# A change to a kernel

A Trainium2 kernel in raw Bass. Each change is traced through the code before it is run; then its result is given, and at the end why.

## The inputs

From the reference program:

~~~python
D_MODEL = 1024
BATCH = 1
SEQ = 512
DEPTH = 2
CHUNK = 64
EPS = 1e-6
HEAD_DIM = 64
A_HEADS = 8
A_KV_HEADS = 2
A_WINDOW = 128
A_WIN_CHUNKS = A_WINDOW // CHUNK
A_WIDTH = A_HEADS * HEAD_DIM
N_BUCKETS = 32
MAX_DISTANCE = 128
R_HEADS = 4
R_QK_DIM = 64
R_V_DIM = 128
R_WIDTH = R_HEADS * R_V_DIM
S_HEADS = 8
S_HEAD_DIM = 64
S_D_INNER = S_HEADS * S_HEAD_DIM
S_STATE = 64
S_GROUPS = 2
S_CONV = 4
S_XBC = S_D_INNER + 2 * S_GROUPS * S_STATE
D_MIX = A_WIDTH + R_WIDTH + S_D_INNER
IN_SPLITS = (A_HEADS * HEAD_DIM, A_KV_HEADS * HEAD_DIM, A_KV_HEADS * HEAD_DIM,
             R_HEADS * R_QK_DIM, R_HEADS * R_QK_DIM, R_WIDTH, R_WIDTH,
             S_D_INNER, S_XBC, S_HEADS)
D_IN = sum(IN_SPLITS)
FFN_DIM = 2816
FFN_CONV = 3
kernel_name = 'hybrid_swa_retention_ssd_convffn'
_drawn_inputs = setup_inputs
def setup_inputs(seed: int = 0) -> dict:
    key = jax.random.key(seed)
    ks = jax.random.split(key, 20)
    f32 = jnp.float32
    def nrm(k, shape, s):
        return jax.random.normal(k, shape, f32) * s
    x = nrm(ks[0], (BATCH, SEQ, D_MODEL), 1.0)
    w_in = nrm(ks[1], (DEPTH, D_MODEL, D_IN), D_MODEL ** -0.5)
    w_out = nrm(ks[2], (DEPTH, D_MIX, D_MODEL), D_MIX ** -0.5)
    norm_mix_g = 1.0 + nrm(ks[3], (DEPTH, D_MODEL), 0.02)
    norm_ffn_g = 1.0 + nrm(ks[4], (DEPTH, D_MODEL), 0.02)
    final_norm_g = 1.0 + nrm(ks[5], (D_MODEL,), 0.02)
    rel_bias = nrm(ks[6], (N_BUCKETS, A_HEADS), 0.5)
    attn_sinks = nrm(ks[7], (DEPTH, A_HEADS), 0.5)
    ret_gn_g = 1.0 + nrm(ks[8], (DEPTH, R_WIDTH), 0.02)
    ssm_conv_w = nrm(ks[9], (DEPTH, S_CONV, S_XBC), S_CONV ** -0.5)
    ssm_conv_b = nrm(ks[10], (DEPTH, S_XBC), 0.01)
    dt0 = jnp.exp(jax.random.uniform(ks[11], (DEPTH, S_HEADS), f32, math.log(1e-3), math.log(1e-1)))
    ssm_dt_bias = dt0 + jnp.log(-jnp.expm1(-dt0))
    ssm_A_log = jnp.log(jax.random.uniform(ks[12], (DEPTH, S_HEADS), f32, 1.0, 16.0))
    ssm_D = 1.0 + nrm(ks[13], (DEPTH, S_HEADS), 0.1)
    ssm_norm_g = 1.0 + nrm(ks[14], (DEPTH, S_D_INNER), 0.02)
    ffn_w_up = nrm(ks[15], (DEPTH, D_MODEL, 2 * FFN_DIM), D_MODEL ** -0.5)
    ffn_conv_w = nrm(ks[16], (DEPTH, FFN_CONV, FFN_DIM), FFN_CONV ** -0.5)
    ffn_conv_b = nrm(ks[17], (DEPTH, FFN_DIM), 0.01)
    ffn_w_down = nrm(ks[18], (DEPTH, FFN_DIM, D_MODEL), FFN_DIM ** -0.5)
    return {'x': x, 'w_in': w_in, 'w_out': w_out, 'norm_mix_g': norm_mix_g,
            'norm_ffn_g': norm_ffn_g, 'final_norm_g': final_norm_g, 'rel_bias': rel_bias,
            'attn_sinks': attn_sinks, 'ret_gn_g': ret_gn_g, 'ssm_conv_w': ssm_conv_w,
            'ssm_conv_b': ssm_conv_b, 'ssm_dt_bias': ssm_dt_bias, 'ssm_A_log': ssm_A_log,
            'ssm_D': ssm_D, 'ssm_norm_g': ssm_norm_g, 'ffn_w_up': ffn_w_up,
            'ffn_conv_w': ffn_conv_w, 'ffn_conv_b': ffn_conv_b, 'ffn_w_down': ffn_w_down}
def setup_inputs(seed=0):
    import zlib
    import numpy as np
    out = dict(_drawn_inputs(seed))
    spreads = {}
    factors = {'norm_ffn_g': 2.763,
     'final_norm_g': 19.777,
     'attn_sinks': 184.208,
     'ret_gn_g': 5.254,
     'ssm_conv_b': 5.392,
     'ssm_norm_g': 3.806,
     'ffn_conv_b': 8.0,
     'rel_bias': 2.868}
    for name, (base, spread) in spreads.items():
        noise = np.random.default_rng([zlib.crc32(name.encode()), seed]).standard_normal(out[name].shape)
        drawn = base * np.exp(spread * noise) if base else spread * noise
        out[name] = __import__('jax').numpy.asarray(drawn.astype(out[name].dtype))
    for name, factor in factors.items():
        out[name] = (out[name] * factor).astype(out[name].dtype)
    return out
~~~

## The kernel

This version passes the check below. Parts that the changes do not touch are left out, as marked.

~~~python
import math
import concourse.bass as bass
from concourse import mybir
from contextlib import ExitStack
DEPTH = 2
D, S, P = 1024, 512, 128
KD = D // P
FFN = 2816
FT = FFN // P
HALVES = ((0, 12), (12, 10))
BLK = 128
NB = S // BLK
CH = 64
NCH = S // CH
EPS = 1e-6
NEG = -1e30
TINY = 1e-30
SLOTS = 4
POOL_SQUARES = 2
FIRST_LOADS = "x0 w0 x1 w1 x2 x3 w2 x4 x5 w3 x6 x7".split()
WARM = 6
U_CONV, U_K, U_V, U_Q, U_RK, U_RQ, U_RV = (0, 1, 2, 3, 5, 7), 4, 6, 8, 12, 14, 16
GROUP = 4
CONV_ORDER = (0, 1, 2, 5, 3, 7)
TOKEN_GROUPS = (U_RK, U_RV)
U_Z, U_RG = (20, 21, 22, 23), (24, 25, 26, 27)
N_IN = 28
U_OUT = N_IN
U_UP = [U_OUT + 24, 0]
U_DN = [U_UP[0] + 2 * HALVES[0][1], 0]
U_UP[1] = U_DN[0] + 8
U_DN[1] = U_UP[1] + 2 * HALVES[1][1]
N_UNITS = U_DN[1] + 8
N_EV = N_UNITS - 2
def unit_tiles():
    return [8] * N_IN + [4] * 24 + [8] * 24 + [12] * 8 + [8] * 20 + [10] * 8
def segments():
    units, unit_end = [None] * GROUP, [5, 6, 7, 11]
    pack_end = {0: 1, 1: 2, 2: 3, 3: 4, 4: 8, 5: 9, 6: 10, 7: 11}
    at, n = GROUP * KD, 11
    for u, tiles in enumerate(unit_tiles()[GROUP:], GROUP):
        if u in TOKEN_GROUPS:
            for k in range(SLOTS):
                pack_end[at // 4 + k] = n + 1 + k
                pack_end[at // 4 + SLOTS + k] = n + 8 + k
            units += [None] * GROUP
            unit_end += [n + 5, n + 6, n + 7, n + 11]
            at, n = at + GROUP * KD, n + 11
        if len(units) > u:
            continue
        runs, k = [], 0
        while k < tiles:
            m = min(4 - at % 4, tiles - k)
            n += 1
            runs.append((at // 4, at % 4, k, m))
            at, k = at + m, k + m
            pack_end[(at - 1) // 4] = n
        units.append(runs)
        unit_end.append(n)
    return units, unit_end, [pack_end[i] for i in range(at // 4)], n
SEGS, UNIT_END, PACK_END, N_SEGS = segments()
N_PACKS = len(PACK_END)
SEG0 = 5
SCHEDULE = (
    "G0 G1 G2 G3 H0 H1 NORM DT L0 U0 DX L1 U1 L2 L3 TT TK D4 U2 DTB D5 D6 DTC U3 CR D7 CX D8 CM BC TOL D9 SA0 D10 D11 SB0 SA1 "
    "GQ0 GQ1 GQ2 GQ3 SB1 SA2 LQ0 QE0 LQ1 QE1 LQ2 QE2 LQ3 QE3 SB2 SA3 GV0 GV1 AS0 GV2 GV3 SB3 AE0 AX0 "
    "LV0 VE0 LV1 VE1 LV2 VE2 AT0 AS1 LV3 AE1 VE3 D20 AX1 AV0 D21 ZM0 ZM1 AT1 AS2 AE2 D22 AX2 AV1 SN0 ZM2 "
    "D23 AT2 SX0 ZM3 AS3 AE3 D24 AX3 AV2 SN1 D25 SX1 D26 AT3 D27 AV3 "
    "RT0 D28 RA0 RT1 D29 RB0 RA1 RT2 D30 RQ0 RB1 RA2 RT3 D31 RQ1 RB2 RA3 D32 RQ2 RB3 D33 RQ3 D34 RN0 RM0 "
    "D35 RX0 D36 RL0 RX1 D37 RL1 D38 RX2 D39 RL2 RX3 D40 RL3 D41 D42 D43 D44 D45 D46 D47 D48 D49 D50 D51"
).split()
def step_of(name):
    head = name.rstrip("0123456789")
    return head, int(name[len(head):]) if len(name) > len(head) else 0
BANKS = {
    "NORM": (1,), "DT": (5,), "TK": (4,), "CM": (4, 5), "BC": (0, 2, 3), "SA": (0,), "SB": (1, 4, 5),
    "AS": (0, 1, 4), "AT": (2, 3), "AV": (5,), "SN": (4,),
    "RT": (0,), "RA": (1, 2), "RB": (3, 4, 5), "RN": (0, 1), "RM": (2, 3),
}
def banks_of(name):
    if name == "FNORM":
        return BANKS["NORM"]
    return BANKS[name] if name in BANKS else BANKS.get(step_of(name)[0], ())
def bank_uses():
    count, number = [0] * 6, {}
    for name in SCHEDULE + ["FNORM"]:
        head, idx = step_of(name)
        banks = banks_of(name)
        for i, b in enumerate(banks):
            if idx == NB - 1 and (head, b) in (("SB", 1), ("RB", 5)):
                continue
            number[(name, i)] = count[b]
            count[b] += 1
    return number, count
BANK_USE, BANK_TOTAL = bank_uses()
ACT_LINKS = 5
DVE_LINKS = 86
KB = 256
OFF = {}
def lay(name, at, size):
    OFF[name] = (at, at + size)
    return at + size
# ... lines 103 to 121 left out
ARENA = _a
# ... lines 123 to 142 left out
def build(nc, a, out):
    f32, f32r = mybir.dt.float32, mybir.dt.float32r
    ALU, ACT, AX = mybir.AluOpType, mybir.ActivationFunctionType, mybir.AxisListType
    with ExitStack() as ctx:
        def sb(name, shape, dt=f32):
            return ctx.enter_context(nc.sbuf_tensor(name, shape, dt))
        def sem(name):
            return ctx.enter_context(nc.semaphore(name))
# ... lines 151 to 158 left out
        rstd, ssq = sb("rstd", [P, S]), sb("ssq", [P, S])
        sq = sb("sq", [P, 2, S])
# ... lines 161 to 165 left out
        consts, par = pieces(c_all, CONSTS), pieces(p_all, PARAMS)
        ident, ones = (consts[n] for n in ("ident", "ones"))
# ... lines 168 to 171 left out
        bias = sb("bias", [P, 4, P])
# ... lines 173 to 175 left out
        scratch = nc.dram_tensor("rel_scratch", (8, 64 * 192), f32, kind="Internal").ap()
        cum_rows = nc.dram_tensor("cum_rows", (8, S), f32, kind="Internal").ap()
        exp_rows = nc.dram_tensor("exp_rows", (8, S), f32, kind="Internal").ap()
        def ar(name, *dims):
            lo, hi = OFF[name]
            v = arena[:, lo:hi]
            if len(dims) == 1:
                return v.rearrange("p (a b) -> p a b", a=dims[0])
            if len(dims) == 2:
                return v.rearrange("p (a b c) -> p a b c", a=dims[0], b=dims[1])
            return v
# ... lines 187 to 206 left out
        yt = arena[:, 0:KD * S].rearrange("p (o s) -> p o s", o=KD)
        dense = [ctx.enter_context(nc.psum_tensor(f"dense{i}", [P, 512], f32)) for i in range(2)]
        M = [ctx.enter_context(nc.psum_tensor(f"mix{i}", [P, 512], f32)) for i in range(6)]
        raw_loaded = [sem(f"raw_loaded{i}") for i in range(SLOTS)]
        hi_ready, lo_ready = sem("w_hi_ready"), sem("w_lo_ready")
        run_done = sem("run_done")
        evac, group_evac = sem("unit_evacuated"), sem("group_unit_evacuated")
        m_ready = [sem(f"mix{i}_ready") for i in range(6)]
        m_free = [sem(f"mix{i}_free") for i in range(6)]
# ... lines 216 to 221 left out
        sq_ready, ssq_added, rstd_ready = sem("sq_ready"), sem("ssq_added"), sem("rstd_ready")
        pool_sq_ready = sem("pool_sq_ready")
        dchain, achain = sem("vector_chain"), sem("scalar_chain")
# ... lines 225 to 229 left out
        cbm_done = sem("cbm_done")
        cs_done, h_done = sem("cs_done"), sem("h_state_done")
        z_silu, yg_done, z_sq, z_sum = sem("z_silu"), sem("yg_done"), sem("z_sq"), sem("z_summed")
        grs, gn_done, s_hi, s_lo = sem("group_rs"), sem("group_normed"), sem("ssd_hi"), sem("ssd_lo")
        lg_in, lg_exp, p_done = sem("lg_in"), sem("lg_exp"), sem("p_done")
        a_hi, a_lo = sem("att_hi"), sem("att_lo")
        rot_done = sem("rot_done")
        qd_done, y_sum = sem("qd_done"), sem("ssd_y_summed")
        g_silu, r_sq, r_rs, rn_done = sem("g_silu"), sem("r_sq"), sem("r_rs"), sem("rn_done")
        r_sqh, r_sql = sem("r_sq_hi"), sem("r_sq_lo")
        r_hi, r_lo = sem("ret_hi"), sem("ret_lo")
        f_scaled, f_conv, f_silu = sem("f_scaled"), sem("f_conv"), sem("f_silu")
        f_prod, f_hi, f_lo = sem("f_prod"), sem("f_hi"), sem("f_lo")
        relt_mm, relt_ready, rel_written = sem("relt_mm"), sem("relt_ready"), sem("rel_written")
        bias_loaded, setup_done = sem("bias_loaded"), sem("setup_done")
        y_ready, stored = sem("y_ready"), sem("stored")
        g_loaded, late_loaded, zeroed = sem("g_loaded"), sem("late_consts_loaded"), sem("zeroed")
        root_ready = sem("root_ready")
        block = ctx.enter_context(nc.Block())
        def bank(b, parts):
            return M[b][:, :].rearrange("p (a c) -> p a c", a=parts)
        def ready(name, i, l):
            return l * BANK_TOTAL[banks_of(name)[i]] + BANK_USE[(name, i)] + 1
        @block.sync
        def _(sp):
            sp.dma_start(x[:, 0, :], a["xT"][0]).then_inc(x_loaded[0], 16)
            sp.dma_start(p_all[:, 0:G_COLS], a["params"][:, 0:G_COLS]).then_inc(g_loaded, 16)
            for i in range(1, KD):
                sp.dma_start(x[:, i, :], a["xT"][i]).then_inc(x_loaded[i], 16)
            sp.dma_start(wdt_raw[:, :], a["wdt"]).then_inc(wdt_loaded, 16)
            sp.dma_start(c_all[:, 0:EARLY], a["consts"][:, 0:EARLY]).then_inc(c_loaded, 16)
            def spread_bias():
                sp.wait_ge(relt_ready, 1)
                sp.dma_start(scratch.rearrange("h (q r) -> h q r", r=192)[:, :, 0:191],
                             relt.unsqueeze(1).broadcast_to([8, CH, 191])).then_inc(rel_written, 16)
            def biases():
                sp.wait_ge(rel_written, 16)
                for h in range(8):
                    t, hh = h // 2, h % 2
                    shear = scratch[h:h + 1, 63:63 + CH * 191].rearrange("o (q r) -> (o q) r", r=191)
                    sp.dma_start(bias[64 * hh:64 * hh + 64, t, :], shear[:, 0:P]).then_inc(bias_loaded, 16)
            for l in range(DEPTH):
                def weights(g0, g1):
                    with sp.Fori(g0, g1) as i:
                        for s in range(SLOTS):
                            sp.wait_ge(lo_ready, i * SLOTS + (l * N_PACKS + SLOTS + s + 1))
                            sp.dma_start(w_raw[:, s, :], a["w"][i * SLOTS + (l * N_PACKS + SLOTS + s)])\
                                .then_inc(raw_loaded[s], 16)
                def spread(n):
                    c = slice(BLK * n, BLK * n + BLK)
                    sp.dma_start(lms[:, n % 2].rearrange("p g j s -> p (g j) s"),
                                 cum_rows[:, c].unsqueeze(0).broadcast_to([P, 8, BLK])).then_inc(bc_loaded[n % 2], 16)
                    if n:
                        for g in range(2):
                            sp.dma_start(css[64 * g:64 * g + 64, n % 2],
                                         exp_rows[4 * g:4 * g + 4, c].unsqueeze(0).broadcast_to([64, 4, BLK]))\
                                .then_inc(ec_loaded[n % 2], 16)
                weights(0, 1)
                if l == 0:
                    sp.dma_start(c_all[:, EARLY:], a["consts"][:, EARLY:]).then_inc(late_loaded, 16)
                    spread_bias()
                weights(1, 2)
                if l == 0:
                    biases()
                weights(2, 5)
                sp.wait_ge(rows_done, l + 1)
                sp.wait_ge(m_free[5], ready("CM", 1, l) + 1)
                for i, rows in enumerate((cum_rows, exp_rows)):
                    for b in range(NB):
                        sp.dma_start(rows[:, BLK * b:BLK * b + BLK], crows[32 * b:32 * b + 8, i, :])\
                            .then_inc(cum_written, 16)
                sp.wait_ge(cum_written, (l + 1) * (16 * 2 * NB))
                spread(0)
                spread(1)
                weights(5, 7)
                sp.wait_ge(m_ready[4], ready("SB0", 1, l))
                sp.wait_ge(m_ready[5], ready("SB0", 2, l))
                spread(2)
                weights(7, 8)
                sp.wait_ge(m_ready[4], ready("SB1", 1, l))
                sp.wait_ge(m_ready[5], ready("SB1", 2, l))
                spread(3)
                weights(8, N_PACKS // SLOTS)
            for o in range(KD):
                sp.wait_ge(y_ready, o + 1)
                sp.dma_start(out[o], yt[:, o, :]).then_inc(stored, 16)
            sp.wait_ge(stored, 16 * KD)
        @block.gpsimd
        def _(pool):
            nc.gpsimd.memset(m_hi[:, 0, :].bitcast(f32), 0.0).then_inc(zeroed, 1)
            nc.gpsimd.memset(tok[:, :], 0.0).then_inc(lo_ready, SLOTS)
            def low(s, pack):
                pool.wait_ge(hi_ready, pack + 1)
                nc.gpsimd.tensor_tensor(w_lo[:, s, :], w_raw[:, s, :], w_hi[:, s, :].bitcast(f32),
                                        ALU.subtract).then_inc(lo_ready, 1)
            for o in range(POOL_SQUARES):
                pool.wait_ge(x_loaded[o], 16)
                nc.gpsimd.tensor_tensor(ssq[:, :] if o == 0 else sq[:, o % 2, :], x[:, o, :], x[:, o, :],
                                        ALU.mult).then_inc(pool_sq_ready, 1)
                low(o, o)
            for s in range(POOL_SQUARES, SLOTS):
                low(s, s)
            def lows(l, g0, g1):
                with pool.Fori(g0, g1) as i:
                    for s in range(SLOTS):
                        low(s, l * N_PACKS + s + i * SLOTS)
            nc.gpsimd.memset(wdt_g[:, :, :], 0.0).then_inc(wdt_zero, 1)
            pool.wait_ge(g_loaded, 16)
            pool.wait_ge(wdt_loaded, 16)
            pool.wait_ge(wdt_zero, 1)
            with pool.Fori(0, DEPTH) as l:
                nc.gpsimd.tensor_tensor(wdt_g[:, :, 0:8],
                                        wdt_raw[:, bass.ds(l * 64, 64)].rearrange("p (k h) -> p k h", h=8),
                                        par["g"][:, bass.ds(l * 2 * KD, KD)].unsqueeze(2).broadcast_to([P, KD, 8]),
                                        ALU.mult).then_inc(wdt_ready, 1)
                at = 1
                for n in range(2):
                    g = (SEGS[U_Z[2 * n + 1] + 2][-1][0] + 1) // SLOTS
                    lows(l, at, g)
                    at = g
                    pool.wait_ge(z_sq, l * 4 + 2 * n + 2)
                    nc.gpsimd.tensor_tensor(sq[:, 0, :], sq[:, 0, :], sq[:, 1, :], ALU.add).then_inc(z_sum, 1)
                lows(l, at, N_PACKS // SLOTS)
                with pool.If(l < DEPTH - 1):
                    for s in range(SLOTS):
                        low(s, l * N_PACKS + (N_PACKS + s))
        @block.scalar
        def _(act):
            links = [0]
            base = [0]
            def link(ins):
                links[0] += 1
                ins.then_inc(achain, 1)
                act.wait_ge(achain, base[0] + links[0])
            def high_tile(e, o):
                nc.scalar.activation(h_hi[:, o, :], x[:, o, :], ACT.Copy,
                                     scale=gcol(e, o)).then_inc(h_hi_ready, 1)
            def square_tile(e, o):
                if o >= 3:
                    act.wait_ge(ssq_added, e * 7 + o - 2)
                dst = ssq[:, :] if o == 0 else sq[:, o % 2, :]
                nc.scalar.activation(dst, x[:, o, :], ACT.Square).then_inc(sq_ready, 1)
            def norm_tile(e, o, l_evac):
                act.wait_ge(evac, l_evac)
                high_tile(e, o)
                square_tile(e, o)
            def rms(e, name, l):
                act.wait_ge(m_ready[1], ready(name, 0, l))
                nc.scalar.activation(rstd[:, :], M[1][:, :], ACT.Ln, scale=1.0 / D,
                                     bias=par["eps"][:, 0:1]).then_inc(m_free[1], 1)
                act.wait_ge(m_free[1], ready(name, 0, l) + 1)
                nc.scalar.activation(rstd[:, :], rstd[:, :], ACT.Exp, scale=-0.5).then_inc(rstd_ready, 1)
            def gcol(e, o):
                return par["g"][:, bass.ds(e * KD + o, 1)]
            act.dma_start(w_raw[:, 0, :], a["w"][0]).then_inc(raw_loaded[0], 16)
# ... lines 385 to 390 left out
            def first_square(o):
                if o >= KD - 2:
                    act.wait_ge(ssq_added, 1)
                dst = sq[:, o % 2, :] if o >= KD - 2 else sq0[:, o, :]
                nc.scalar.activation(dst, x[:, o, :], ACT.Square).then_inc(sq_ready, 1)
            for name in FIRST_LOADS:
                i = int(name[1:])
# ... lines 398 to 400 left out
                else:
                    act.wait_ge(raw_loaded[i], 16)
                    nc.scalar.activation(w_hi[:, i, :], w_raw[:, i, :], ACT.Copy).then_inc(hi_ready, 1)
                if i >= POOL_SQUARES and name[0] == "x":
                    first_square(i)
            act.wait_ge(p_loaded, 16)
            with act.Fori(0, DEPTH) as l:
# ... lines 408 to 410 left out
                def hi_pack(slot, group, free):
                    act.wait_ge(raw_loaded[slot], (l * (N_PACKS // SLOTS) + group + 1) * 16)
                    act.wait_ge(run_done, l * N_SEGS + (SEG0 + free))
                    nc.scalar.activation(w_hi[:, slot, :], w_raw[:, slot, :], ACT.Copy).then_inc(hi_ready, 1)
                def hi_to(last):
                    while packs[0] <= last:
                        p = packs[0]
                        hi_pack(p % SLOTS, p // SLOTS, PACK_END[p - SLOTS])
                        packs[0] += 1
                def conv_silu(n):
                    t = U_CONV.index(n)
                    dst = bcT[:, t, :] if t < 2 else xs[:, t - 2, :]
                    act.wait_ge(conv_summed, l * 6 + CONV_ORDER.index(n) + 1)
                    nc.scalar.activation(dst, dst, ACT.Silu).then_inc(conv_done, 1)
                def split_from(dst, src, done):
                    nc.scalar.activation(dst, src, ACT.Copy).then_inc(done, 1)
                for name in SCHEDULE:
                    step, n = step_of(name)
                    if step == "NORM":
                        act.wait_ge(m_ready[1], ready(name, 0, l))
                        nc.scalar.activation(rstd[:, :], M[1][:, :], ACT.Sqrt, scale=1.0 / D,
                                             bias=par["eps"][:, 0:1]).then_inc(m_free[1], 1)
                        nc.scalar.preload_act_table(ACT.Silu)
                    elif step == "G":
# ... lines 435 to 512 left out
                    elif step == "AS":
                        act.wait_ge(m_ready[4], ready(name, 2, l))
                        nc.scalar.activation(vwin[:, n % 2, :, :], M[4][:, 0:2 * P].rearrange(
                            "p (c d) -> p c d", c=2), ACT.Copy).then_inc(m_free[4], 1)
                    elif step == "AE":
                        act.wait_ge(lg_in, l * 4 + n + 1)
                        link(nc.scalar.activation(sk[:, :], sk[:, :], ACT.Exp))
                        nc.scalar.activation(lg, lg, ACT.Exp).then_inc(lg_exp, 1)
                    elif step == "AT":
                        for c in range(2):
                            act.wait_ge(m_ready[2 + c], ready(name, c, l))
                            nc.scalar.activation(pt[:, c, :], M[2 + c][:, :], ACT.Copy).then_inc(m_free[2 + c], 1)
                    elif step == "AV":
                        b = banks_of(name)[0]
# ... lines 527 to 530 left out
                    elif step == "RT":
                        act.wait_ge(m_ready[0], ready(name, 0, l))
                        nc.scalar.activation(qkt[:, n % 2], bank(0, 4), ACT.Copy).then_inc(m_free[0], 1)
                    elif step == "RB":
                        for j in range(2):
                            act.wait_ge(m_ready[3 + j], ready(name, j, l))
                            dst = ar("ry", 2, 2)[:, :, j, BLK * n:BLK * n + BLK]
                            nc.scalar.activation(dst, M[3 + j][:, 0:2 * P].rearrange("p (t s) -> p t s", t=2),
                                                 ACT.Copy).then_inc(m_free[3 + j], 1)
                        c = slice(BLK * n, BLK * n + BLK)
                        for j in range(2):
                            act.wait_ge(m_free[3 + j], ready(name, j, l) + 1)
                        nc.scalar.activation(rsq[:, :, c], ry[:, :, c], ACT.Square).then_inc(r_sq, 1)
                        act.wait_ge(r_sq, l * NB + n + 1)
                        nc.scalar.activation(m_hi[:, 8:12, c], rsq[:, :, c], ACT.Copy).then_inc(r_sqh, 1)
                    elif step == "RM":
                        where = [("RN0", 0), ("RN0", 1), ("RM0", 0), ("RM0", 1)]
                        for t, (name, i) in enumerate(where):
                            act.wait_ge(m_ready[t], ready(name, i, l))
                            nc.scalar.activation(rs4[t], M[t][:, :], ACT.Ln, scale=1.0 / P,
                                                 bias=par["eps"][:, 0:1]).then_inc(m_free[t], 1)
                        hi_to(packs[0] + 1)
                        for t, (name, i) in enumerate(where):
                            act.wait_ge(m_free[t], ready(name, i, l) + 1)
                            nc.scalar.activation(rs4[t], rs4[t], ACT.Exp, scale=-0.5).then_inc(r_rs, 1)
                    elif step == "RX":
                        act.wait_ge(rn_done, l * 4 + n + 1)
                        split_from(m_hi[:, 8 + n, :], ry[:, n, :], r_hi)
                for half, (g0, ng) in enumerate(HALVES):
# ... lines 560 to 565 left out
                    with act.Fori(0, ng) as i:
                        fi = l * FT + g0 + i
                        for s in (0, 1):
                            hi_pack(s, p0 // SLOTS + 1 + i, e0 + i * 4 + s + 1)
                        act.wait_ge(evac, l * N_EV + (U_UP[half] + 1) + i * 2)
                        nc.scalar.activation(fy, fpad[:, 2:2 + S], ACT.Identity,
                                             scale=par["fconv"][:, bass.ds(fi * 4 + 2, 1)],
                                             bias=par["fconv"][:, bass.ds(fi * 4 + 3, 1)])\
                            .then_inc(f_scaled, 1)
                        act.wait_ge(f_conv, fi + 1)
                        nc.scalar.activation(fs, fy, ACT.Silu).then_inc(f_silu, 1)
                        for s in (2, 3):
                            hi_pack(s, p0 // SLOTS + 1 + i, e0 + i * 4 + s + 1)
                        act.wait_ge(f_prod, fi + 1)
                        nc.scalar.activation(m_hi[:, bass.ds(i, 1), :], fg.unsqueeze(1), ACT.Copy)\
                            .then_inc(f_hi, 1)
                    packs[0] = p0 + 4 * ng + 4
                    for n in range(U_DN[half], U_DN[half] + 8):
                        hi_to(SEGS[n][-1][0] + 2)
                        if half == 1 and n < U_DN[1] + KD - 1:
                            norm_tile(l * 2 + 2, n - U_DN[1], l * N_EV + n + 1)
                act.wait_ge(evac, l * N_EV + (N_UNITS - 1) + 1)
                square_tile(l * 2 + 2, KD - 1)
                with act.If(l < DEPTH - 1):
                    high_tile(l * 2 + 2, KD - 1)
                    hi_to(N_PACKS + SLOTS - 1)
                assert links[0] == ACT_LINKS, links
            rms(4, "NORM", DEPTH)
        @block.vector
        def _(dve):
            V = nc.vector
            links = [0]
            base = [0]
            def link(ins):
                links[0] += 1
                ins.then_inc(dchain, 1)
                dve.wait_ge(dchain, base[0] + links[0])
            def gcol(e, o):
                return par["g"][:, bass.ds(e * KD + o, 1)]
            for i in (1, 2, 3, 5):
                V.memset(rstd[:, i:i + 1], 0.0).then_inc(m_free[i], 1)
            V.memset(rstd[:, 8:9], 0.0).then_inc(run_done, SEG0)
            V.memset(rstd[:, 6:7], 0.0).then_inc(evac, 2)
            V.memset(rstd[:, 7:8], 0.0).then_inc(sq_ready, POOL_SQUARES)
            for i in range(2):
                link(V.memset(pad[:, i, 0:3], 0.0))
            dve.wait_ge(g_loaded, 16)
            def low_tile(e, o):
                dve.wait_ge(h_hi_ready, e * 8 + o + 1)
                V.scalar_tensor_tensor(h_lo[:, o, :], x[:, o, :], gcol(e, o), h_hi[:, o, :].bitcast(f32),
                                       ALU.mult, ALU.subtract).then_inc(h_lo_ready, 1)
            def sum_tile(e, o):
                dve.wait_ge(sq_ready, e * 8 + o + 1)
                if o > 1:
                    dve.wait_ge(ssq_added, e * 7 + o - 1)
                V.tensor_tensor(ssq[:, :], ssq[:, :], sq[:, o % 2, :], ALU.add).then_inc(ssq_added, 1)
            def norm_tile(e, o):
                low_tile(e, o)
                if o:
                    sum_tile(e, o)
            def first_sum(o):
                if o < POOL_SQUARES:
                    dve.wait_ge(pool_sq_ready, o + 1)
                dve.wait_ge(sq_ready, o + 1)
                if o > 1:
                    dve.wait_ge(ssq_added, o - 1)
                src = sq[:, o % 2, :] if o < POOL_SQUARES or o >= KD - 2 else sq0[:, o, :]
                V.tensor_tensor(ssq[:, :] if o == KD - 1 else M[0][:, :],
                                ssq[:, :] if o == 1 else M[0][:, :], src, ALU.add).then_inc(ssq_added, 1)
            for o in range(KD):
                low_tile(0, o)
# ... lines 637 to 643 left out
            for o in (KD - 2, KD - 1):
                first_sum(o)
            dve.wait_ge(ssq_added, KD - 1)
            V.memset(vmean[:, 0:1], 0.0).then_inc(m_free[0], 1)
            dve.wait_ge(c_loaded, 16 * N_CONST_LOADS)
            link(V.tensor_copy(ones_r[:, :], ones[:, :]))
            dve.wait_ge(p_loaded, 16)
            with dve.Fori(0, DEPTH) as l:
                base[0] = l * DVE_LINKS
                links[0] = 3
                def lo_from(dst, src, hi, done):
                    V.tensor_tensor(dst, src, hi.bitcast(f32), ALU.subtract).then_inc(done, 1)
# ... lines 656 to 672 left out
                for name in SCHEDULE:
# ... lines 674 to 764 left out
                        def heads(t, at):
                            return t[:, at:at + 8].unsqueeze(2).broadcast_to([P, 8, 64])
# ... lines 767 to 885 left out
                    elif step == "VE":
# ... lines 887 to 892 left out
                        V.scalar_tensor_tensor(vtok[:, n], src, rstdc[:, n:n + 1],
                                               vmean[:, :].unsqueeze(2).broadcast_to([P, 4, P]),
                                               ALU.mult, ALU.subtract).then_inc(evac, 1)
                    elif step == "RA":
                        dec = consts["decin"][:, :].rearrange("p (t j s) -> p t j s", t=2, j=2)
# ... lines 898 to 938 left out
                for half, (g0, ng) in enumerate(HALVES):
                    k0 = links[0]
                    e0 = UNIT_END[U_UP[half] - 1]
                    with dve.Fori(0, ng) as i:
                        fi = l * FT + g0 + i
                        if half == 0:
                            dve.wait_ge(rstd_ready, l * 2 + 2)
                        dve.wait_ge(run_done, l * N_SEGS + (SEG0 + e0 + 2) + i * 4)
                        V.tensor_tensor(fpad[:, 2:2 + S], dense[0][:, :], rstd[:, :], ALU.mult).then_inc(evac, 1)
                        dve.wait_ge(evac, l * N_EV + (U_UP[half] + 1) + i * 2)
                        dve.wait_ge(f_scaled, fi + 1)
                        ins = V.scalar_tensor_tensor(fy, fpad[:, 1:1 + S], par["fconv"][:, bass.ds(fi * 4 + 1, 1)],
                                                     fy, ALU.mult, ALU.add)
                        ins.then_inc(dchain, 1)
                        dve.wait_ge(dchain, base[0] + (k0 + 1) + i)
                        V.scalar_tensor_tensor(fy, fpad[:, 0:S], par["fconv"][:, bass.ds(fi * 4, 1)],
                                               fy, ALU.mult, ALU.add).then_inc(f_conv, 1)
                        dve.wait_ge(run_done, l * N_SEGS + (SEG0 + e0 + 4) + i * 4)
                        V.tensor_tensor(fb, dense[1][:, :], rstd[:, :], ALU.mult).then_inc(evac, 1)
                        dve.wait_ge(evac, l * N_EV + (U_UP[half] + 2) + i * 2)
                        dve.wait_ge(f_silu, fi + 1)
                        V.tensor_tensor(fg, fs, fb, ALU.mult).then_inc(f_prod, 1)
                        dve.wait_ge(f_prod, fi + 1)
                        dve.wait_ge(f_hi, fi + 1)
                        V.tensor_tensor(m_lo[:, bass.ds(i, 1), :], fg.unsqueeze(1),
                                        m_hi[:, bass.ds(i, 1), :].bitcast(f32), ALU.subtract).then_inc(f_lo, 1)
                    links[0] = k0 + ng
                    for n in range(U_DN[half], U_DN[half] + 8):
                        o = n - U_DN[half]
                        dve.wait_ge(run_done, l * N_SEGS + (SEG0 + UNIT_END[n]))
                        V.tensor_tensor(x[:, o, :], dense[n % 2][:, :], x[:, o, :], ALU.add).then_inc(evac, 1)
                        if half == 1 and o:
                            low_tile(l * 2 + 2, o - 1)
                        if half == 1 and 1 < o < KD - 1:
                            sum_tile(l * 2 + 2, o - 1)
                with dve.If(l < DEPTH - 1):
                    low_tile(l * 2 + 2, KD - 1)
                    for o in (KD - 2, KD - 1):
                        sum_tile(l * 2 + 2, o)
                assert links[0] == 3 + DVE_LINKS, links
            dve.wait_ge(rstd_ready, 2 * DEPTH + 1)
            for o in range(KD):
                V.scalar_tensor_tensor(yt[:, o, :], x[:, o, :], par["g"][:, 2 * DEPTH * KD + o:2 * DEPTH * KD + o + 1],
                                       rstd[:, :], ALU.mult, ALU.mult).then_inc(y_ready, 1)
        @block.tensor
        def _(pe):
            T = nc.tensor
            def mm(dst, lhsT, rhs, start=True, stop=True):
                return T.matmul(dst, lhsT, rhs, start=start, stop=stop)
            pe.wait_ge(zeroed, 1)
            for _ in range(WARM):
                mm(M[5][:, :], m_hi[:, 0, 0:P], m_hi[:, 0, :])
            pe.wait_ge(rel_loaded, 16)
            mm(M[4][0:8, 0:191], relw, relh).then_inc(relt_mm, 1)
            def last_run(d, run, src_hi, src_lo, wait_for_tile):
                slot, pack, t0, k0, m = run
                pe.wait_ge(hi_ready, pack + 1)
                hi = [w_hi[:, slot, P * (t0 + j):P * (t0 + j) + P] for j in range(m)]
                lo = [w_lo[:, slot, P * (t0 + j):P * (t0 + j) + P] for j in range(m)]
                for j in range(m - 1):
                    wait_for_tile(k0 + j)
                    mm(d, hi[j], src_hi(k0 + j), start=k0 + j == 0, stop=False)
# ... lines 1001 to 1006 left out
                mm(d, lo[-1], src_hi(k0 + m - 1), start=False, stop=False)
                mm(d, hi[-1], src_lo(k0 + m - 1), start=False, stop=True).then_inc(run_done, 1)
            def unit(bankno, number, runs, src_hi, src_lo, wait_for_tile=None):
                pe.wait_ge(evac, number + 1)
                d = dense[bankno][:, :]
                last = runs[-1][3] + runs[-1][4] - 1
                for slot, pack, t0, k0, m in runs:
                    if wait_for_tile is not None and k0 + m - 1 == last and m > 1:
                        last_run(d, runs[-1], src_hi, src_lo, wait_for_tile)
                        continue
                    pe.wait_ge(hi_ready, pack + 1)
                    for j in range(m):
                        w = w_hi[:, slot, P * (t0 + j):P * (t0 + j) + P]
                        k = k0 + j
                        if wait_for_tile is not None:
                            wait_for_tile(k)
                        mm(d, w, src_hi(k), start=k == 0, stop=False)
                        mm(d, w, src_lo(k), start=False, stop=False)
                    pe.wait_ge(lo_ready, pack + 1 + SLOTS)
                    for j in range(m):
                        k = k0 + j
                        ins = mm(d, w_lo[:, slot, P * (t0 + j):P * (t0 + j) + P], src_hi(k),
                                 start=False, stop=k == last)
                    ins.then_inc(run_done, 1)
            def h_tile(event):
                def wait(k):
                    pe.wait_ge(h_hi_ready, event * 8 + k + 1)
                    pe.wait_ge(h_lo_ready, event * 8 + k + 1)
                return wait
            h_src = (lambda k: h_hi[:, k, :], lambda k: h_lo[:, k, :])
            def m_src(t0):
                return (lambda k: m_hi[:, t0 + k, :], lambda k: m_lo[:, t0 + k, :])
            def norm(e, name, l):
                pe.wait_ge(c_loaded, 16 * N_CONST_LOADS)
                pe.wait_ge(ssq_added, e * 7 + 7)
                take(name, 0, l)
                mm(M[1][:, :], ones[:, :], ssq[:, :]).then_inc(m_ready[1], 1)
            def take(name, i, l):
                pe.wait_ge(m_free[banks_of(name)[i]], ready(name, i, l))
            with pe.Fori(0, DEPTH) as l:
                def dense_unit(n, src, wait_for_tile=None):
                    runs = [(p % SLOTS, l * N_PACKS + p, t0, k0, m) for p, t0, k0, m in SEGS[n]]
                    unit(n % 2, l * N_EV + n - 2, runs, *src, wait_for_tile)
                token_banks = (M[2], M[3], dense[0], dense[1])
                group_banks = (dense[0], dense[1], M[2], M[3])
                def group_mm(u, k, low, start=False, stop=False):
                    w = (w_lo if low else w_hi)[:, k % SLOTS, P * u:P * u + P]
                    d = group_banks[u][:, :]
                    ins = mm(d, w, h_hi[:, k, :], start, stop)
                    return ins if low else mm(d, w, h_lo[:, k, :], False, False)
# ... lines 1057 to 1069 left out
                def group_pack(k):
                    if k == 0:
                        first_pack()
                    else:
                        h_tile(l * 2)(k)
                        pe.wait_ge(hi_ready, l * N_PACKS + k + 1)
                        for u in range(GROUP):
                            group_mm(u, k, False)
                    pe.wait_ge(lo_ready, l * N_PACKS + k + 1 + SLOTS)
                    for u in range(GROUP):
                        ins = group_mm(u, k, True)
                    ins.then_inc(run_done, 1)
                def group_high(u):
                    for k in range(SLOTS, KD):
                        h_tile(l * 2)(k)
                        pe.wait_ge(hi_ready, l * N_PACKS + k + 1)
                        group_mm(u, k, False)
                def group_low(u):
                    for k in range(SLOTS, KD):
                        pe.wait_ge(lo_ready, l * N_PACKS + k + 1 + SLOTS)
                        ins = group_mm(u, k, True, stop=k == KD - 1)
                    ins.then_inc(run_done, 1)
                def group_last(u):
                    for k in range(SLOTS, KD):
                        group_mm(u, k, False)
                        group_mm(u, k, True, stop=k == KD - 1).then_inc(run_done, 1)
                def token_mm(t, k, low, start=False, stop=False):
                    w = (w_lo if low else w_hi)[:, k % SLOTS, :]
                    c = slice(BLK * t, BLK * t + BLK)
                    d = token_banks[t][:, :]
                    ins = mm(d, h_hi[:, k, c], w, start, stop)
                    return ins if low else mm(d, h_lo[:, k, c], w, False, False)
                def token_pack(u, k):
                    pe.wait_ge(hi_ready, l * N_PACKS + 2 * u + k + 1)
                    for t in range(NB):
                        if k == 0 and u == U_RK and t < 2:
                            take("AT0", t, l)
                        elif k == 0:
                            pe.wait_ge(evac, l * N_EV + u + t + 1 - GROUP)
                        token_mm(t, k, False, start=k == 0)
                    pe.wait_ge(lo_ready, l * N_PACKS + 2 * u + k + 1 + SLOTS)
                    for t in range(NB):
                        ins = token_mm(t, k, True)
                    ins.then_inc(run_done, 1)
# ... lines 1114 to 1126 left out
                def ret_tile(k):
                    pe.wait_ge(r_lo, l * 4 + k + 1)
                for name in SCHEDULE:
# ... lines 1130 to 1297 left out
                    elif step == "RB":
                        pe.wait_ge(qd_done, l * NB + n + 1)
                        pe.wait_ge(evac, l * N_EV + U_RV + NB)
                        for j in range(2):
                            take(name, j, l)
# ... lines 1303 to 1324 left out
                    elif step in ("RN", "RM"):
                        for j in range(2):
# ... lines 1327 to 1329 left out
                            mm(M[t][:, :], ones_r[:, :], m_hi[:, 8 + t, :], True, False)
                            mm(M[t][:, :], ones_r[:, :], m_lo[:, 8 + t, :], False, True).then_inc(m_ready[t], 1)
                for half, (g0, ng) in enumerate(HALVES):
                    p0 = SEGS[U_UP[half]][0][0]
                    def up(u, i):
                        runs = [(2 * u + s, l * N_PACKS + (p0 + 2 * u + s) + i * 4, 0, 4 * s, 4) for s in range(2)]
                        unit(u, l * N_EV + (U_UP[half] - 2 + u) + i * 2, runs, *h_src,
                             h_tile(l * 2 + 1) if half == 0 and u == 0 else None)
                    def g_tile(k):
                        if k in (0, ng - 1):
                            pe.wait_ge(f_lo, l * FT + (g0 + ng - 1 + (k > 0)))
                    with pe.Fori(0, ng) as i:
                        if half == 0:
                            up(0, i)
                            with pe.If(i < 1):
                                norm(l * 2 + 1, "FNORM", l)
                            up(1, i)
                        else:
                            up(0, i)
                            up(1, i)
                    for n in range(U_DN[half], U_DN[half] + 8):
                        dense_unit(n, m_src(0), g_tile if n == U_DN[half] else None)
            take("NORM", 0, DEPTH)
            pe.wait_ge(ssq_added, DEPTH * 14 + KD - 3)
            mm(M[1][:, :], ones[:, :], ssq[:, :], True, False)
            for o in (KD - 2, KD - 1):
                pe.wait_ge(sq_ready, DEPTH * 16 + o + 1)
                ins = mm(M[1][:, :], ones[:, :], sq[:, o % 2, :], False, o == KD - 1)
            ins.then_inc(m_ready[1], 1)
CONSTS = {"ident": P, "ones": P, "sel": 8, "causal": P, "cos": 64 * NB, "sin": 64 * NB,
          "decin": 4 * P, "qdec": 2 * P, "kdec": 4, "gch": 2}
PARAMS = {"g": (2 * DEPTH + 1) * KD, "sconv": DEPTH * 30, "sng": DEPTH * 4, "gng": DEPTH * 4,
          "fconv": DEPTH * FT * 4, "D": DEPTH * 4, "sinks": DEPTH * 4, "dtb": DEPTH * 8, "alog": DEPTH * 8, "eps": 1}
N_CONST_LOADS = 1
G_COLS = PARAMS["g"]
EARLY = sum(CONSTS[n] for n in ("ident", "ones", "sel", "causal"))
def pieces(tile, widths):
    at, views = 0, {}
    for n, w in widths.items():
        views[n] = tile[:, at:at + w]
        at += w
    return views
def constants():
    import numpy as np
    f = np.float32
    c = {"ident": np.eye(P, dtype=f), "ones": np.ones((P, P), f)}
    i = np.arange(P)
    c["sel"] = (i[:, None] % 32 == np.arange(8)[None, :]).astype(f)
# ... lines 1378 to 1380 left out
    ang = np.tile(ang.astype(np.float64), (2, 1)).reshape(64, NB, P).transpose(2, 1, 0)
# ... lines 1382 to 1386 left out
    scale = 64 ** -0.5
# ... lines 1388 to 1417 left out
    def unit(w, out_cols):
        tiles.extend(w[P * k:P * k + P][:, out_cols] for k in range(w.shape[0] // P))
# ... lines 1420 to 1438 left out
    tiles.extend(np.zeros((P, P), np.float32) for _ in range(4 * SLOTS))
    t = np.stack(tiles).reshape(-1, 4, P, P)
    return np.ascontiguousarray(t.transpose(0, 2, 1, 3)).reshape(-1, P, 512)
def lay_out(i):
    import numpy as np
    def arr(n):
        return np.asarray(i[n])
    def by_feature(v):
        return np.ascontiguousarray(v.reshape(v.shape[0], -1, P).transpose(2, 0, 1)).reshape(P, -1)
# ... lines 1448 to 1466 left out
    for n, v in (("dtb", "ssm_dt_bias"), ("alog", "ssm_A_log")):
        p[n] = np.tile(arr(v).reshape(1, -1), (P, 1))
# ... lines 1469 to 1471 left out
def kernel(**inputs):
# ... lines 1473 to 1478 left out
    a = {n: nc.dram_tensor("in_" + n, v.shape, f32, kind="ExternalInput").ap() for n, v in arrays.items()}
    out = nc.dram_tensor("out_y", (KD, P, S), f32, kind="ExternalOutput").ap()
# ... lines 1481 to 1485 left out
~~~

## The check

Each version is built for the chip and then run in the instruction-level simulator with its race detector on. The run must end, and the outputs must be finite and agree with the reference within bounds. A version can fail by a data race, a semaphore race, a deadlock, NaN or inf, wrong values, a read of memory that it has not written, or a refusal by the build. The simulator fills memory that was never written with NaN and refuses most reads of bytes that still belong to an earlier tile. The race detector takes semaphore waits and drains, with what follows from them, as order. Queue order serves between TensorE's matmuls and transposes, except in the row-tile case below; on another engine it does not order a compute instruction's write after an earlier compute instruction's read, whatever the distance. It also counts as data races, when nothing orders them, two engines on one PSUM bank and 32-partition quadrant, reads included; two matmuls from different row tiles of one tiling mode into one bank and quadrant; and two Pool instructions in which different Q7 cores both read or both write the same 16 partitions, the cores being counted from each operand's start partition. A wait on an engine's compute instruction covers its earlier compute instructions. Most reads of SBUF or PSUM bytes last written under another tensor's name are refused, padding included.

## Change 1, to the kernel above

~~~diff
--- before.py
+++ after.py
@@ -61,6 +61,8 @@
 SEGS, UNIT_END, PACK_END, N_SEGS = segments()
 N_PACKS = len(PACK_END)
 SEG0 = 5
+POOL_TILES = (4, 5)
+OUT_ORDER = (0, 1, 4, 2, 3, 5, 6, 7)
 SCHEDULE = (
     "G0 G1 G2 G3 H0 H1 NORM DT L0 U0 DX L1 U1 L2 L3 TT TK D4 U2 DTB D5 D6 DTC U3 CR D7 CX D8 CM BC TOL D9 SA0 D10 D11 SB0 SA1 "
     "GQ0 GQ1 GQ2 GQ3 SB1 SA2 LQ0 QE0 LQ1 QE1 LQ2 QE2 LQ3 QE3 SB2 SA3 GV0 GV1 AS0 GV2 GV3 SB3 AE0 AX0 "
@@ -245,6 +247,9 @@
         y_ready, stored = sem("y_ready"), sem("stored")
         g_loaded, late_loaded, zeroed = sem("g_loaded"), sem("late_consts_loaded"), sem("zeroed")
         root_ready = sem("root_ready")
+        total_ready, last_root, inverse_ready = sem("total_ready"), sem("last_root"), sem("inverse_ready")
+        rstd_spread, scaled_ready, pool_y = sem("rstd_spread"), sem("scaled_ready"), sem("pool_y_ready")
+        total, inverse = sb("total", [P, NB]), sb("inverse", [P, NB])
         block = ctx.enter_context(nc.Block())
         def bank(b, parts):
             return M[b][:, :].rearrange("p (a c) -> p a c", a=parts)
@@ -310,8 +315,11 @@
                 sp.wait_ge(m_ready[5], ready("SB1", 2, l))
                 spread(3)
                 weights(8, N_PACKS // SLOTS)
-            for o in range(KD):
-                sp.wait_ge(y_ready, o + 1)
+            for o in OUT_ORDER:
+                if o in POOL_TILES:
+                    sp.wait_ge(pool_y, POOL_TILES.index(o) + 1)
+                else:
+                    sp.wait_ge(y_ready, o + 1 - sum(t < o for t in POOL_TILES))
                 sp.dma_start(out[o], yt[:, o, :]).then_inc(stored, 16)
             sp.wait_ge(stored, 16 * KD)
         @block.gpsimd
@@ -353,6 +361,10 @@
                 with pool.If(l < DEPTH - 1):
                     for s in range(SLOTS):
                         low(s, l * N_PACKS + (N_PACKS + s))
+            pool.wait_ge(rstd_spread, 1)
+            for i, o in enumerate(POOL_TILES):
+                pool.wait_ge(scaled_ready, i + 1)
+                nc.gpsimd.tensor_tensor(yt[:, o, :], yt[:, o, :], rstd[:, :], ALU.mult).then_inc(pool_y, 1)
         @block.scalar
         def _(act):
             links = [0]
@@ -584,13 +596,23 @@
                         hi_to(SEGS[n][-1][0] + 2)
                         if half == 1 and n < U_DN[1] + KD - 1:
                             norm_tile(l * 2 + 2, n - U_DN[1], l * N_EV + n + 1)
-                act.wait_ge(evac, l * N_EV + (N_UNITS - 1) + 1)
-                square_tile(l * 2 + 2, KD - 1)
                 with act.If(l < DEPTH - 1):
+                    act.wait_ge(evac, l * N_EV + (N_UNITS - 1) + 1)
+                    square_tile(l * 2 + 2, KD - 1)
                     high_tile(l * 2 + 2, KD - 1)
                     hi_to(N_PACKS + SLOTS - 1)
                 assert links[0] == ACT_LINKS, links
-            rms(4, "NORM", DEPTH)
+            nc.scalar.preload_act_table(ACT.Sqrt)
+            for o in POOL_TILES:
+                nc.scalar.activation(yt[:, o, :], x[:, o, :], ACT.Copy, scale=gcol(2 * DEPTH, o))\
+                    .then_inc(scaled_ready, 1)
+            act.wait_ge(evac, DEPTH * N_EV + 2)
+            square_tile(2 * DEPTH, KD - 1)
+            act.wait_ge(total_ready, 1)
+            nc.scalar.activation(total[:, :], total[:, :], ACT.Sqrt, scale=1.0 / D,
+                                 bias=par["eps"][:, 0:1]).then_inc(last_root, 1)
+            act.wait_ge(m_ready[2], DEPTH * BANK_TOTAL[2] + 1)
+            nc.scalar.activation(rstd[:, :], M[2][:, :], ACT.Copy).then_inc(rstd_spread, 1)
         @block.vector
         def _(dve):
             V = nc.vector
@@ -965,21 +987,37 @@
                     links[0] = k0 + ng
                     for n in range(U_DN[half], U_DN[half] + 8):
                         o = n - U_DN[half]
+                        if half == 1 and o == KD - 1:
+                            low_tile(l * 2 + 2, o - 1)
+                            sum_tile(l * 2 + 2, o - 1)
+                            continue
                         dve.wait_ge(run_done, l * N_SEGS + (SEG0 + UNIT_END[n]))
                         V.tensor_tensor(x[:, o, :], dense[n % 2][:, :], x[:, o, :], ALU.add).then_inc(evac, 1)
                         if half == 1 and o:
                             low_tile(l * 2 + 2, o - 1)
-                        if half == 1 and 1 < o < KD - 1:
+                        if half == 1 and o > 1:
                             sum_tile(l * 2 + 2, o - 1)
+                def last_evac(layer):
+                    dve.wait_ge(run_done, layer * N_SEGS + (SEG0 + N_SEGS))
+                    V.tensor_tensor(x[:, KD - 1, :], dense[1][:, :], x[:, KD - 1, :], ALU.add).then_inc(evac, 1)
                 with dve.If(l < DEPTH - 1):
+                    last_evac(l)
                     low_tile(l * 2 + 2, KD - 1)
-                    for o in (KD - 2, KD - 1):
-                        sum_tile(l * 2 + 2, o)
+                    sum_tile(l * 2 + 2, KD - 1)
                 assert links[0] == 3 + DVE_LINKS, links
-            dve.wait_ge(rstd_ready, 2 * DEPTH + 1)
+            last_evac(DEPTH - 1)
+            dve.wait_ge(m_ready[1], ready("NORM", 0, DEPTH))
+            V.tensor_copy(inverse[:, :], M[1][:, 0:NB]).then_inc(dchain, 1)
+            dve.wait_ge(dchain, DEPTH * DVE_LINKS + 3 + 1)
+            V.tensor_tensor(total[:, :], inverse[:, :], M[1][:, NB:2 * NB], ALU.add).then_inc(total_ready, 1)
+            dve.wait_ge(last_root, 1)
+            V.reciprocal(inverse[:, :], total[:, :]).then_inc(inverse_ready, 1)
+            dve.wait_ge(m_ready[3], DEPTH * BANK_TOTAL[3] + 1)
             for o in range(KD):
-                V.scalar_tensor_tensor(yt[:, o, :], x[:, o, :], par["g"][:, 2 * DEPTH * KD + o:2 * DEPTH * KD + o + 1],
-                                       rstd[:, :], ALU.mult, ALU.mult).then_inc(y_ready, 1)
+                if o not in POOL_TILES:
+                    V.scalar_tensor_tensor(yt[:, o, :], x[:, o, :],
+                                           par["g"][:, 2 * DEPTH * KD + o:2 * DEPTH * KD + o + 1],
+                                           M[3][:, :], ALU.mult, ALU.mult).then_inc(y_ready, 1)
         @block.tensor
         def _(pe):
             T = nc.tensor
@@ -1350,12 +1388,19 @@
                     for n in range(U_DN[half], U_DN[half] + 8):
                         dense_unit(n, m_src(0), g_tile if n == U_DN[half] else None)
             take("NORM", 0, DEPTH)
-            pe.wait_ge(ssq_added, DEPTH * 14 + KD - 3)
-            mm(M[1][:, :], ones[:, :], ssq[:, :], True, False)
-            for o in (KD - 2, KD - 1):
-                pe.wait_ge(sq_ready, DEPTH * 16 + o + 1)
-                ins = mm(M[1][:, :], ones[:, :], sq[:, o % 2, :], False, o == KD - 1)
+            pe.wait_ge(ssq_added, DEPTH * 14 + KD - 2)
+            for b in range(NB):
+                mm(M[1][:, b:b + 1], ssq[:, BLK * b:BLK * b + BLK], ones[:, 0:1])
+            pe.wait_ge(sq_ready, DEPTH * 16 + KD)
+            for b in range(NB):
+                ins = mm(M[1][:, NB + b:NB + b + 1], sq[:, 1, BLK * b:BLK * b + BLK], ones[:, 0:1])
             ins.then_inc(m_ready[1], 1)
+            pe.wait_ge(inverse_ready, 1)
+            for i in (3, 2):
+                pe.wait_ge(m_free[i], DEPTH * BANK_TOTAL[i] + 1)
+                for b in range(NB):
+                    ins = mm(M[i][:, BLK * b:BLK * b + BLK], inverse[:, b:b + 1].broadcast_to([P, P]), ident[:, :])
+                ins.then_inc(m_ready[i], 1)
 CONSTS = {"ident": P, "ones": P, "sel": 8, "causal": P, "cos": 64 * NB, "sin": 64 * NB,
           "decin": 4 * P, "qdec": 2 * P, "kdec": 4, "gch": 2}
 PARAMS = {"g": (2 * DEPTH + 1) * KD, "sconv": DEPTH * 30, "sng": DEPTH * 4, "gng": DEPTH * 4,
~~~

### Trace

**Step 1. Hunks in order.**
- Constants: adds `POOL_TILES = (4, 5)` and `OUT_ORDER`.
- Names: adds six semaphores and the tiles `total` and `inverse`, each [P, 4] fp32.
- sync: new output order, waiting on `pool_y` or on `y_ready` with a reduced count.
- gpsimd: multiplies `yt[4]` and `yt[5]` by `rstd` in place.
- scalar: square of tile 7 moves into the `If`. After the loop it adds a table preload, two scaled copies to `yt`, square 7, a root on `total`, and a copy of M[2] to `rstd`.
- vector, loop: the last evacuation moves to `last_evac`; `sum_tile(6)` is done before it.
- vector, tail: M[1] to `inverse` and `total`, a reciprocal, and six output tiles read from M[3].
- tensor: eight one-column matmuls into M[1], then four broadcasts each into M[3] and M[2].

**Step 2. Evacuation counts.** Unit numbers: U_UP[0] = 52, U_DN[0] = 76, U_UP[1] = 84, U_DN[1] = 104, N_UNITS = 112, N_EV = 110. The last unit is 111, which is odd, so `dense[1]` in `last_evac` is its bank. The wait is `layer * N_SEGS + (SEG0 + N_SEGS)`, and `UNIT_END[111]` is the final `n`, which is N_SEGS. At l = 0 it runs in the `If`; for layer 1 it runs after the loop. The increments are still 110 per layer plus the initial 2. The scalar wait `DEPTH * N_EV + 2` = 222 equals the old l = 1 value 110 + 111 + 1. It holds only after the last evacuation.

**Step 3. Does the early `sum_tile(6)` deadlock?** Take l = 1, e = 4. At o = 6 the vector engine evacuates unit 110, then runs `low_tile(5)` and `sum_tile(5)`. At o = 7 `low_tile(6)` waits `h_hi_ready` 39 and `sum_tile(6)` waits `sq_ready` 39. Both come from scalar `norm_tile(4, 6)`, which waits evacuation of unit 110, already issued, and `ssq_added` 32, met by sum 4. Unit 111 on TensorE needs evacuation of unit 109 only. No cycle. At l = 0 the vector then evacuates tile 7, which releases the scalar square and high of tile 7, and then `low_tile(7)` and `sum_tile(7)` follow. `low_tile(7)` reads the new x[7] after `h_hi_ready`, which is behind the evacuation's completion. At o = 7 `sum_tile(6)` waits `ssq_added` e*7 + 5, so the read-modify-write of `ssq` is chained.

**Step 4. Sum counts at the end.** Events 0 to 3 give 28 increments of `ssq_added`; event 4 gives sums 1 to 6, total 34. TensorE waits `DEPTH * 14 + KD - 2` = 34, so `ssq` holds tiles 0 to 6. Scalar `square_tile(4, 7)` waits 4*7 + 7 - 2 = 33, sum 5, the last reader of `sq[:, 1, :]`. It brings `sq_ready` to 40, and TensorE waits 32 + 8 = 40. No later vector write of `ssq` exists, because `sum_tile(7)` is inside `If(l < DEPTH - 1)`.

**Step 5. Do the small matmuls compute the sums?** `lhsT` is ssq[:, 128 tokens], `rhs` is ones[:, 0:1]: the output is [128, 1], the partition sum for each token. Block b goes to column b, tile 7's to column 4 + b. All start with `start=True`. A start clears bits over the bank but not the data, as the Trainium skill's PSUM page states, and nothing here accumulates. The eight columns survive. `take("NORM", 0, DEPTH)` orders the bank after the layer's last scalar read, and the increment is on the last matmul.

**Step 6. The vector tail.** The wait is `ready("NORM", 0, DEPTH)`, which is 2*T1 + 1, the new increment. The copy M[1] to `inverse` increments `dchain`. The links were three before the loop and 86 per layer, asserted, so 175; the wait is 176. The add has one PSUM input, legal. `total_ready` leads scalar to the root in place; `last_root` leads to the reciprocal. That reciprocal overwrites `inverse`, which the add read. Is that write after read ordered? The scalar root waited on the add's completion and the vector waits on the root, so yes. The value is 1/sqrt(total/D + eps), as needed.

**Step 7. Broadcasts.** `lhsT` is `inverse[:, b:b+1]` repeated over 128 columns, `rhs` is `ident`: out[m, n] = inverse[n, b] in every partition, at columns 128b + n. That matches the token axis. A step of 0 in the free dimension keeps the partitions in dim 0. The Trainium skill does not say that such a stationary operand is barred; its partition rule concerns dim 0 only. All operands are fp32 and `inverse` is waited through `inverse_ready`.

**Step 8. M[2] and M[3] counts.** The m_free sems start at 1 and gain T per layer: `ready(name, i, 1)` needs the per-layer total to equal BANK_TOTAL. After two layers they are 2T + 1, which is the wait, and the last readers are the RM `Ln` activations. m_ready is 2T, then 2T + 1 by the new matmuls, the values waited. The FFN uses neither bank. Vector reads M[3] while TensorE writes M[2], and scalar reads only M[2]: no shared bank.

**Step 9. `rstd` overwritten by scalar.** Its last vector readers are the FFN multiplies. The vector reaches the reciprocal after them, TensorE waits `inverse_ready`, scalar waits M[2]. Ordered. Pool then waits `rstd_spread`.

**Step 10. Early writes to yt[4], yt[5].** These are arena columns 2048 to 3071, written before unit 111 ends. Which temporaries lie there? The layout is in left-out lines. Scalar has waited for the evacuation of unit 110, after the FFN loop, so vector accesses of `fy`, `fb`, `fg` are complete. Scalar's own reads of them are followed by vector waits on `f_silu` and `f_hi`, so they are ordered too. Attention and retention readers on TensorE precede `run_done` values that the vector waited on. Only TensorE's `m_hi` and `m_lo` reads for unit 111 are still live. Those are declared outside the printed lines; they are used as float32r with bitcasts back to f32, unlike the f32 arena, but nothing printed proves them separate. That remains the one residual doubt.

**Step 11. Pool and output.** `scaled_ready` 1 and 2 precede the in-place multiplies; operands are SBUF only, all from partition 0. The x[4] and x[5] reads by scalar follow their evacuations. `y_ready` is 1 to 4 for tiles 0 to 3, then 5 and 6 for tiles 6 and 7; sync computes 7 - 2 = 5 and 8 - 2 = 6. `pool_y` is 1 for tile 4 and 2 for tile 5. Eight stores give 128. The vector's read of x[7] lies behind the scalar's wait on that evacuation through `last_root`.

**Step 12. Weighing.** Counts, banks and arithmetic close. The riskiest access is the scalar write of `yt[4]` during unit 111, closed for FFN temporaries by `act.wait_ge(evac, l_evac)` in `norm_tile`; next is the rewrite of `inverse`, closed by `dve.wait_ge(last_root, 1)`. The forecast is a pass, with some doubt over the unprinted arena layout and the zero-step stationary operand.

Verdict before the run: it passes the check (chance of passing: 85 in 100).

### Result

The version passed the check. It also gave the right result on a Trainium2 chip.

## Why change 1 passed

A near version failed with a data race:

~~~text
PsumBankConflict: PSUM bank conflict (core 0): Activation READ(mix3) and the earlier DVE READ(mix3) both use PSUM bank 5, partitions 0-31, and nothing orders them: the earlier instruction is DVE instruction #967 and engine Activation is only synchronized with DVE instructions through #962.
[cut]
~~~

From that version to this one:

~~~diff
--- before.py
+++ after.py
@@ -612,7 +612,6 @@
             nc.scalar.activation(total[:, :], total[:, :], ACT.Sqrt, scale=1.0 / D,
                                  bias=par["eps"][:, 0:1]).then_inc(last_root, 1)
-            act.wait_ge(m_ready[3], DEPTH * BANK_TOTAL[3] + 1)
-            act.wait_ge(y_ready, 1)
-            nc.scalar.activation(rstd[:, :], M[3][:, :], ACT.Copy).then_inc(rstd_spread, 1)
+            act.wait_ge(m_ready[2], DEPTH * BANK_TOTAL[2] + 1)
+            nc.scalar.activation(rstd[:, :], M[2][:, :], ACT.Copy).then_inc(rstd_spread, 1)
         @block.vector
         def _(dve):
@@ -1398,8 +1397,9 @@
             ins.then_inc(m_ready[1], 1)
             pe.wait_ge(inverse_ready, 1)
-            pe.wait_ge(m_free[3], DEPTH * BANK_TOTAL[3] + 1)
-            for b in range(NB):
-                ins = mm(M[3][:, BLK * b:BLK * b + BLK], inverse[:, b:b + 1].broadcast_to([P, P]), ident[:, :])
-            ins.then_inc(m_ready[3], 1)
+            for i in (3, 2):
+                pe.wait_ge(m_free[i], DEPTH * BANK_TOTAL[i] + 1)
+                for b in range(NB):
+                    ins = mm(M[i][:, BLK * b:BLK * b + BLK], inverse[:, b:b + 1].broadcast_to([P, P]), ident[:, :])
+                ins.then_inc(m_ready[i], 1)
 CONSTS = {"ident": P, "ones": P, "sel": 8, "causal": P, "cos": 64 * NB, "sin": 64 * NB,
           "decin": 4 * P, "qdec": 2 * P, "kdec": 4, "gch": 2}
~~~

The place where this could most easily have broken is the read-back of the broadcast 1/rms. Two engines need it: the vector engine multiplies six output tiles by `M[3][:, :]`, and scalar copies it to `rstd` for Pool, which cannot read PSUM. In the passing version TensorE runs `for i in (3, 2):`. Scalar waits `m_ready[2]` and executes `nc.scalar.activation(rstd[:, :], M[2][:, :], ACT.Copy)`, so each reader has its own bank.

The near version filled only M[3]. Scalar waited `act.wait_ge(y_ready, 1)`, which covers the first of six vector reads, and then read M[3] itself. The message names Activation READ(mix3) against DVE READ(mix3), bank 5, DVE instruction #967, with order only through #962. From #962 to #967 is six instructions, so #962 is likely the first output multiply and #967 the sixth. mix3 being bank 5 agrees with two `dense` banks ahead of `mix0`.

The deciding rule is stated by the check and by the Trainium skill's PSUM page: two engines on one bank and quadrant conflict, reads against reads included. TensorE's writes to M[2] while vector reads M[3] are in different banks. The `m_free[2]` and `m_free[3]` waits keep those writes behind the earlier readers.

The trace in hindsight. The forecast was right. Step 8 decided it: "Vector reads M[3] while TensorE writes M[2], and scalar reads only M[2]: no shared bank", with both free counts closed.

Step 10 is false in "Only TensorE's `m_hi` and `m_lo` reads for unit 111 are still live". After scalar's wait for unit 110, the vector engine still has `low_tile(5)`, `sum_tile(5)`, `low_tile(6)` and `sum_tile(6)`, which touch `h_hi`, `h_lo`, `ssq` and `sq`. TensorE also reads `w_hi` and `w_lo`.

Recounted and holding: 222, 39, 34, 40, 176.

Step 10 rested on the left-out arena layout. The pass settles that doubt for the simulator. The right chip result supports the zero-step stationary operand of step 7.

Step 12 ranked the `yt[4]` write first and left the bank split out.

To carry over. When a PSUM result gains a reader on a second engine, check that its wait covers the last read by the first engine, not just the first read, or that each engine reads a bank of its own; reads against reads conflict too.
